# A change to a kernel

A Trainium2 kernel in Tile. Each change is traced through the code before it is run; then its result is given, and at the end why.

## The inputs

From the reference program:

~~~python
D_MODEL = 1024
BATCH = 1
SEQ = 256
DEPTH = 1
D_MIX = D_MODEL
D_CONF = D_MIX // 4
D_ATT = D_MIX // 4
D_SC = D_MIX // 4
D_POOL = D_MIX - D_CONF - D_ATT - D_SC
HEAD_DIM = 64
N_ATT_HEADS = D_ATT // HEAD_DIM
CONF_KERNEL = 31
SC_KERNEL = 3
POOL_WINDOWS = (2, 4, 8, 16)
N_POOL_GROUPS = len(POOL_WINDOWS)
POOL_GROUP_DIM = D_POOL // N_POOL_GROUPS
D_FF = 4 * D_MODEL
D_PLE = 256
Q_BLOCK = 128
EPS = 1e-6
SPLITS = (2 * D_CONF, D_ATT, D_ATT, D_ATT, N_ATT_HEADS, D_SC, D_SC, D_SC, D_POOL)
D_IN = sum(SPLITS)
SPLIT_IDX = tuple(int(s) for s in np.cumsum(SPLITS)[:-1])
DEPTH_2 = 2
N_EVEN = (DEPTH_2 + 1) // 2
N_ODD = DEPTH_2 // 2
ROPE_THETA = 10000.0
MLA_HEADS = 8
MLA_Q_LORA = 384
MLA_KV_LORA = 256
MLA_NOPE = 64
MLA_ROPE = 32
MLA_V = 64
DIFF_HEADS = 4
DIFF_HD = 64
DIFF_V = 2 * DIFF_HD
A_IN = MLA_Q_LORA + MLA_KV_LORA + MLA_ROPE + 2 * DIFF_HEADS * 2 * DIFF_HD + DIFF_HEADS * DIFF_V
A_MIX = MLA_HEADS * MLA_V + DIFF_HEADS * DIFF_V
SSM_HEADS = 8
def setup_inputs(seed=0):
    out = dict(first_inputs(seed))
    for name, value in second_inputs(seed + 1).items():
        if name != "x":
            out[name + "_2"] = value
    return out
def setup_inputs(seed=0):
    import zlib
    import numpy as np
    out = dict(_drawn_inputs(seed))
    spreads = {}
    factors = {'b_forget': 8.0,
     'conf_ln_g': 2.872,
     'conf_ln_b': 7.677,
     'pool_scale': 2.773,
     'g_ple_pre': 5.235,
     'a_q_norm_2': 8.0,
     'a_kv_norm_2': 8.0,
     'a_lq1_2': 5.757,
     'a_lk1_2': 200.0,
     'a_subln_2': 9.11,
     's_conv_b_2': 6.762,
     's_d_2': 200.0,
     's_norm_2': 39.65,
     'h_g_norm_2': 72.714,
     'h_lower_bound_2': 8.0,
     'norm_ffn_2': 5.936,
     'a_lq2_2': 5.433,
     'a_lk2_2': 4.901,
     's_dt_bias_2': 8.0,
     's_a_log_2': 8.0}
    for name, (base, spread) in spreads.items():
        noise = np.random.default_rng([zlib.crc32(name.encode()), seed]).standard_normal(out[name].shape)
        drawn = base * np.exp(spread * noise) if base else spread * noise
        out[name] = jnp.asarray(drawn.astype(out[name].dtype))
    for name, factor in factors.items():
        out[name] = (out[name] * factor).astype(out[name].dtype)
    return out
~~~

## The kernel

This version passes the check below. Parts that the changes do not touch are left out, as marked.

~~~python
from contextlib import ExitStack
import numpy as np
import concourse.bass as bass
import concourse.tile as tile
from concourse import mybir
F32 = mybir.dt.float32
F32R = mybir.dt.float32r
U32 = mybir.dt.uint32
AF = mybir.ActivationFunctionType
ALU = mybir.AluOpType
AX = mybir.AxisListType
P = 128
D = 1024
HD = 512
# ... lines 15 to 26 stand in the diff
def tall(cols, kt, step):
    return [(c, (k, min(k + step, kt))) for c in cols for k in range(0, kt, step)]
def spans(*ends):
# ... lines 30 to 37 stand in the diff
U_ATT = tall(C_ATT, 8, 2)
U_UQ = tall(spans(384, 768), 3, 2)
U_UKV = tall(spans(1024), 2, 1)
# ... lines 41 to 58 left out
class Net:
    def __init__(self, ctx, tc, I, out):
        self.tc, self.nc, self.I, self.out = tc, tc.nc, I, out
        ep = lambda n, b, **k: ctx.enter_context(tc.tile_pool(name=n, bufs=b, **k))
# ... lines 63 to 69 stand in the diff
        for b in range(NB):
# ... lines 71 to 77 stand in the diff
        self.bg = [[], []]
    def late_consts(self):
        nc = self.nc
        self.tri = self.const("tri", [P, P], self.I["c_tri"])
        self.negm = self.const("negm", [P, P], self.I["c_neg"])
        one = self.cst.tile([P, 8], F32, name="one")
        nc.gpsimd.memset(one, 1.0)
        self.ones = one[:, 0:1].to_broadcast([P, P])
        self.mhalf = self.cst.tile([P, 8], F32, name="mhalf")
        nc.gpsimd.memset(self.mhalf, -0.5)
    def const(self, name, shape, src, dt=F32):
# ... lines 89 to 94 left out
    def t(self, tag, shape, dt=F32):
        return self.wk.tile(shape, dt, tag=tag, name=self.name(tag), bufs=self.bufs.get(tag, 1))
    def s(self, n=8, p=P):
        return self.sm.tile([p, n], F32, tag="s", name=self.name("s"))
    def psum(self, tag, shape=(P, 512)):
        return self.ps.tile(list(shape), F32, tag=tag, name=self.name("p" + tag), bufs={"A": 6, "T": 2}[tag])
# ... lines 101 to 105 left out
    def gain(self, name):
        g = self.gp.tile([P, D], F32, tag="g", name=self.name("g"))
        self.nc.sync.dma_start(g, self.I[name].partition_broadcast(P))
        return g
    def pack(self, tag, total, items):
        t = self.t(tag, [P, total])
        o, out = 0, []
        for name, shape, bc in items:
            n = int(np.prod(shape))
            v = t[:, o:o + n]
            o += n
            if name is not None:
                self.nc.sync.dma_start(v, self.I[name].partition_broadcast(P) if bc else self.I[name])
            if len(shape) > 1:
                ax = "abcd"[:len(shape)]
                v = v.rearrange("p (" + " ".join(ax) + ") -> p " + " ".join(ax), **dict(zip(ax, shape)))
            out.append(v)
        assert o <= total, (tag, o, total)
        return out
    def rstd(self, ss, n, N):
        g = self.nc.gpsimd
        m, r = self.s(), self.s()
        g.tensor_scalar(m[:, :n], ss, 1.0 / N, EPS, op0=ALU.mult, op1=ALU.add)
        g.tensor_tensor(r[:, :n], m[:, :n], self.mhalf[:, :n], ALU.pow)
        return r
    def sumsq(self, src, out, scale=1.0):
        j = self.t("t2", [P, src.shape[-1]])
        self.nc.scalar.activation(j, src, AF.Square, scale=scale, accum_out=out)
    def tr4(self, srcs):
        ps = self.psum("T", [P, 4, P])
# ... lines 136 to 142 left out
    def tsplit(self, src, n, hl):
        ps = self.tr4([src[:, i * P:(i + 1) * P] for i in range(n)])
        self.split((hl[0][:, :n, :], hl[1][:, :n, :]), ps[:, :n, :])
# ... lines 146 to 149 left out
    def enter(self, b, h):
        nc = self.nc
# ... lines 152 to 198 stand in the diff
        raw = self.wp.tile([P, SLOT], F32, tag="raw", name=f"raw{i}", bufs=NRAW)
        nc.sync.dma_start(raw[:, :n], src)
        hi = self.wp.tile([P, SLOT], F32R, tag="whi", name=f"whi{i}", bufs=NSPLIT)
# ... lines 202 to 218 left out
    def chunks(self, name, units):
        src = self.I[name]
        o, out = 0, []
        for p in units:
            u = p[-1]
            n = usize(u)
            out.append((src[o:o + P * n].rearrange("(p n) -> p n", p=P), n, p))
            o += P * n
        return out
# ... lines 228 to 291 stand in the diff
    def log1pexp(self, x, n):
        nc = self.nc
        v = nc.vector
        a, u, d, r, z, s2, p, o = (self.s() for _ in range(8))
        v.scalar_tensor_tensor(a[:, :n], x, -1.0, x, op0=ALU.mult, op1=ALU.max)
        nc.scalar.activation(u[:, :n], a[:, :n], AF.Exp, scale=-1.0)
        v.tensor_scalar(d[:, :n], u[:, :n], 2.0, None, op0=ALU.add)
        v.reciprocal(r[:, :n], d[:, :n])
# ... lines 300 to 305 stand in the diff
        v.tensor_tensor(o[:, :n], p[:, :n], z[:, :n], ALU.mult)
        return o
    def soft(self, sc, out, G, scale):
        nc = self.nc
        mx, nm, sm, rs = self.s(), self.s(), self.s(), self.s()
# ... lines 311 to 317 left out
    def keysT(self, S, heads, kb, eng):
        tp = self.tr4([S(h)[:, kb * P:(kb + 1) * P] for h in heads])
# ... lines 320 to 322 left out
    def proj(self, name):
        st = self.st
        def fn(b, pay, w):
            ((c0, c1), (k0, k1)) = pay[0]
            h = c0 // HD
            if k0 == 0:
# ... lines 329 to 335 stand in the diff
        v = nc.vector
        st = self.st
# ... lines 338 to 349 left out
        def conf(b, ps):
# ... lines 351 to 377 left out
            yield
            tp = self.tr4([xn[:, 0:128], xn[:, 128:256]])
# ... lines 380 to 385 stand in the diff
                    nc.tensor.matmul(po[:, m, :], wpw[:, k, m * P:(m + 1) * P], su[:, k, :], start=k == 0, stop=k == 1)
            self.split(self.part(st[b]["ct"][0], 0, 2), po[:, 0:2, :])
        def forget(b, ps):
            c = self.t("t1", [P, 256])
            nc.scalar.activation(c, ps[:, 0:256], AF.Copy, scale=self.R[b])
            st[b]["scc"] = c
# ... lines 392 to 398 stand in the diff
            pc = self.psum("T")
# ... lines 400 to 402 left out
            cq = self.s()
# ... lines 404 to 410 left out
            ckm = self.t("t2", [P, 4, P])
# ... lines 412 to 418 stand in the diff
            q = self.t("t2", [P, 512])
# ... lines 420 to 433 stand in the diff
                w = pss[:, 0:2 * K].rearrange("p (a k) -> p a k", a=2)
                nc.tensor.matmul(w, QT[:, i, :], KTz[:, i, :, 0:K], start=True, stop=True)
                for j in range(2):
                    h = 2 * i + j
                    if b:
                        v.scalar_tensor_tensor(S[:, j, 0:P], w[:, j, 0:P], cq[:, h:h + 1], ck0[:, h, :],
# ... lines 440 to 455 stand in the diff
                for kb in range(b + 1):
                    nc.tensor.matmul(po[o:o + 64, h // 2, :], V[:, kb, h * 64:(h + 1) * 64], PT[kb][:, h, :],
# ... lines 458 to 461 left out
            for g in range(4):
# ... lines 463 to 466 left out
                if b:
# ... lines 468 to 473 stand in the diff
                nc.tensor.matmul(po[o:o + 64, g // 2, :], wpl[o:o + 64, g // 2, :], dT[o:o + 64, g // 2, :],
                                 start=True, stop=True)
            for m in range(2):
                hi, lo = (t[:, 2 + m, :] for t in st[b]["ct"][1])
# ... lines 478 to 480 left out
        def sconv(b, ps):
            tt = self.t("t2", [P, 512])
            v.scalar_tensor_tensor(tt[:, 0:256], ps[:, 0:256], self.R[b], st[b]["scc"], op0=ALU.mult, op1=ALU.mult)
            nc.scalar.activation(tt[:, 256:512], ps[:, 256:512], AF.Copy, scale=self.R[b])
# ... lines 485 to 490 stand in the diff
                v.tensor_scalar(a, cT[:, g, b * P:b * P + P], wsc[:, g, 0:1], None, op0=ALU.mult)
# ... lines 492 to 498 stand in the diff
            (c0, c1), (k0, k1) = pay[0]
# ... lines 500 to 506 left out
            if k1 == 8:
                self.task(b, parts[[c[0] for c in C_IN1].index(c0)](b, ps))
        return fn
# ... lines 510 to 515 stand in the diff
                if k0 == 0:
# ... lines 517 to 528 stand in the diff
                    st[b]["dn", h] = self.psum("A")
                rr = st[b]["r", j]
# ... lines 531 to 537 stand in the diff
        st = self.st
        def fn(b, pay, w):
# ... lines 540 to 560 left out
            if k1 == 8:
                sg = self.t("t2", [P, HD])
# ... lines 563 to 573 stand in the diff
                rr = st[b]["r", j]
                if k0 == 0:
                    st[b]["dn"] = [self.psum("A") for _ in range(2)]
                for h in range(2):
# ... lines 578 to 584 stand in the diff
            ps = st[b]["up"]
# ... lines 586 to 597 stand in the diff
        v = nc.vector
        st = self.st
# ... lines 600 to 602 left out
        DV = self.t("P4b", [P, 2, 512])
        rope, qn, kvn, sub, lv, kpe = self.pack("P6", 1536, [
# ... lines 605 to 642 left out
        def dqk(name):
            def run(b, ps):
                t = self.t("t2", [P, 8, 64])
                rot(t, ps.rearrange("p (n w) -> p n w", n=8), 8, 32, self.R[b], rope[:, b, 64:128], rope[:, b, 128:192])
                yield
                f = t.rearrange("p n w -> p (n w)")
                tp = self.tr4([f[:, i * P:(i + 1) * P] for i in range(4)])
                if name == "q":
                    st[b]["dq"] = self.t("t2", [P, 4, P])
                    nc.scalar.activation(st[b]["dq"], tp, AF.Copy)
# ... lines 653 to 658 stand in the diff
            w = ps[:, 0:G * K].rearrange("p (g k) -> p g k", g=G)
# ... lines 660 to 670 stand in the diff
                                 DKz[:, h, :, 0:K], start=True, stop=True)
# ... lines 672 to 681 stand in the diff
                        nc.tensor.matmul(po[:, i, :], PT[:, 2 * kb + i, :], DV[:, kb, h * P:(h + 1) * P],
                                         start=kb == 0, stop=kb == b)
# ... lines 684 to 701 stand in the diff
            nc.scalar.activation(Q[:, :, 0:64], q[:, :, 0:64], AF.Copy)
            rot(Q[:, :, 64:96], q[:, :, 64:96], 4, 16, 1.0, rope[:, b, 0:32], rope[:, b, 32:64])
            yield
            tp = self.tr4([Q[:, h, :] for h in range(4)])
# ... lines 706 to 708 left out
        def ukv(b, i, ps):
# ... lines 710 to 714 left out
            yield
# ... lines 716 to 721 stand in the diff
            for h0 in range(0, 4, G):
                pss = self.psum("A")
                for h in range(G):
# ... lines 725 to 735 stand in the diff
                for kb in range(b + 1):
# ... lines 737 to 743 stand in the diff
            if name == "in":
                if c0 == 0 and k0 == 0:
                    st[b]["ct"] = [self.xhalf(), self.xhalf()]
                if k0 == 0:
                    st[b]["acc"] = self.psum("A")
                ps = st[b]["acc"][:, :n]
# ... lines 750 to 760 stand in the diff
                if k1 == 3:
# ... lines 762 to 767 stand in the diff
                    self.mm3(st[b]["kv"][h], lambda k: (x[0][:, k, :], x[1][:, k, :]), range(k0, k1), w, 1024, h * HD,
                             h * HD + HD, k0 == 0, k1 == 2)
# ... lines 770 to 772 left out
    def mixer3(self, _):
        nc = self.nc
        v, gp = nc.vector, nc.gpsimd
        st = self.st
# ... lines 777 to 798 left out
        def evict(b, ps):
            t = self.t("t2", [P, 512])
            nc.scalar.activation(t, ps, AF.Copy, scale=self.R[b])
            return [t[:, i * P:(i + 1) * P] for i in range(4)]
        def hf(b, ps):
            t = evict(b, ps)
            yield
# ... lines 806 to 811 stand in the diff
                v.tensor_scalar(T[:, h, :], T[:, h, :], lb[:, 4 + h:5 + h], lb[:, h:h + 1], op0=ALU.mult, op1=ALU.add)
                v.tensor_scalar(k[:, h, :], k[:, h, :], lb[:, 4 + h:5 + h], None, op0=ALU.mult)
# ... lines 814 to 821 stand in the diff
                    nc.tensor.matmul(p[:, h, :], k[:, h, :], q[:, h, :], start=True, stop=True)
                return p
# ... lines 824 to 829 stand in the diff
# ... lines 830 to 834 left out
                t0, t1 = T4[:, :, 0, 0:1], T4[:, :, 1, 0:1]
                v.tensor_tensor(q4[:, :, 1, :], q4[:, :, 1, :], t0.to_broadcast([P, m, n]), ALU.mult)
                gp.tensor_tensor(k4[:, :, 0, :], k4[:, :, 0, :], t1.to_broadcast([P, m, n]), ALU.mult)
# ... lines 838 to 851 stand in the diff
            for h in range(4):
                c = slice(h * P, (h + 1) * P)
# ... lines 854 to 856 left out
            o = self.t("t2", [P, 4, P])
            nc.scalar.activation(o, p, AF.Copy)
# ... lines 859 to 865 stand in the diff
        def hg(b, ps):
# ... lines 867 to 873 stand in the diff
                t = evict(b, ps)
                yield
                tp = self.tr4(t)
                gs = slice(4 * half, 4 * half + 4)
                nc.scalar.activation(XB[:, gs, b, 3:], tp, AF.Copy)
                if b == 0:
                    nc.scalar.activation(XB[:, gs, 1, 0:3], tp[:, :, P - 3:], AF.Copy)
                c = self.t("t2", [P, 4, P])
                for i in range(4):
                    g = 4 * half + i
                    a = c[:, i, :]
# ... lines 885 to 893 stand in the diff
                    nc.scalar.activation(st[b]["xs"], tp.rearrange("p a b -> p (a b)"), AF.Copy)
                    return
                pcb = self.psum("T", [P, 4, P])
                for g in range(2):
                    nc.tensor.matmul(pcb[:, g, :], c[:, g, :], c[:, 2 + g, :], start=True, stop=True)
                st[b]["cbm"] = self.t("t1", [P, 2, P])
                v.tensor_tensor(st[b]["cbm"], pcb[:, 0:2, :], self.tri.unsqueeze(1).to_broadcast([P, 2, P]), ALU.mult)
                if b == 0:
                    gp.tensor_copy(B0, c[:, 0:2, :])
                else:
                    p2 = self.psum("T", [P, 4, P])
                    for g in range(2):
# ... lines 906 to 911 stand in the diff
            nc.scalar.activation(z[:, 0:256], ps[:, 0:256], AF.Silu, scale=self.R[b])
# ... lines 913 to 919 stand in the diff
            gp.memset(ap[:, 8:], 0.0)
            v.tensor_tensor(ap[:, 0:8], dt, ah, ALU.mult)
            p = self.psum("T", [P, 4, P])
# ... lines 923 to 938 stand in the diff
                E = self.t("t2", [P, 4, P])
# ... lines 940 to 943 left out
# ... lines 944 to 949 stand in the diff
# ... lines 950 to 972 left out
        def fin(b, ps):
# ... lines 974 to 990 stand in the diff
            if c0 == 0 and k0 == 0:
                st[b]["ct"] = [self.xhalf(), self.xhalf()]
            if k0 == 0:
                st[b]["acc"] = self.psum("A")
            ps = st[b]["acc"][:, :n]
            self.mm3(ps, self.xof(b), range(k0, k1), w, n, 0, n, k0 == 0, k1 == 8)
# ... lines 997 to 1004 stand in the diff
# ... lines 1005 to 1015 left out
def _chunks(w, units):
    out = []
    for (n0, n1), (k0, k1) in units:
        c = w[k0 * P:k1 * P, n0:n1].reshape(k1 - k0, P, n1 - n0)
        out.append(c.transpose(1, 0, 2).reshape(-1))
    return out
# ... lines 1022 to 1051 left out
def prepare(inp):
    a = {k: np.asarray(v) for k, v in inp.items()}
    o = _consts()
    cat = lambda parts: np.concatenate(parts)
# ... lines 1056 to 1058 left out
    ix = np.r_[0:512, 1796:2052, 1280:1284, 512:1024, 1024:1280, 2052:2308, 1284:1796]
    o["w_in"] = cat(_chunks(w[:, ix], U_IN1))
    o["w_out"] = cat(_chunks(a["w_out"][0], U_SQ))
# ... lines 1062 to 1072 stand in the diff
    for l in range(2):
        o[f"w_ffn2_{l}"] = cat([_chunks(a[names[u[0]]][l], u[2:])[0] for u in ffn2_units()])
# ... lines 1075 to 1091 left out
def kernel(**inputs):
# ... lines 1093 to 1096 left out
    I = {k: nc.dram_tensor(f"in_{k}", v.shape, mybir.dt.from_np(v.dtype), kind="ExternalInput").ap()
# ... lines 1098 to 1103 left out
~~~

## The check

Each version is built for the chip and then run in the instruction-level simulator with its race detector on. The run must end, and the outputs must be finite and agree with the reference within bounds. A version can fail by a data race, a semaphore race, a deadlock, NaN or inf, wrong values, a read of memory that it has not written, or a refusal by the build. The simulator fills memory that was never written with NaN and refuses most reads of bytes that still belong to an earlier tile. Tile gives a tile its slot at its first write; tiles of one tag take their slots in the order in which the code first writes them, while other ready work may be reordered; a deadlock over slots is found when the kernel is built. The race detector takes semaphore waits and drains, with what follows from them, as order. Queue order serves between TensorE's matmuls and transposes, except in the row-tile case below; on another engine it does not order a compute instruction's write after an earlier compute instruction's read, whatever the distance. It also counts as data races, when nothing orders them, two engines on one PSUM bank and 32-partition quadrant, reads included; two matmuls from different row tiles of one tiling mode into one bank and quadrant; and two Pool instructions in which different Q7 cores both read or both write the same 16 partitions, the cores being counted from each operand's start partition. A wait on an engine's compute instruction covers its earlier compute instructions. Most reads of SBUF or PSUM bytes last written under another tensor's name are refused, padding included.

## Change 1, to the kernel above

~~~diff
--- before.py
+++ after.py
@@ -15,12 +15,11 @@
 NB = 2
 EPS = 1e-6
 SLOT = 1024
-NSPLIT = 10
+NSPLIT=7
 NRAW = 4
-LAG = 6
-PUMP = 1
+LAG=4
 XBUFS = 6
-T2BUFS = 12
+T2BUFS=22
 T1BUFS = 8
 def usize(u):
     return (u[0][1] - u[0][0]) * (u[1][1] - u[1][0])
@@ -30,8 +29,8 @@
     return list(zip((0,) + ends[:-1], ends))
 C_IN1 = spans(512, 772, 1284, 1796, 2308)
 C_SQ = spans(512, 1024)
-C_ATT = spans(384, 672, 1184, 1696, 2208)
-C_REC = spans(512, 1024, 1536, 2048, 2560, 2824, 3080, 3592)
+C_ATT = spans(288, 672, 1184, 1696, 2208)
+C_REC = spans(264, 776, 1288, 1800, 2312, 2824, 3080, 3592)
 U_IN1 = tall(C_IN1, 8, 2)
 U_SQ = tall(C_SQ, 8, 2)
 U_PP = tall(spans(1024), 2, 1)
@@ -63,7 +62,7 @@
         self.cst, self.wp, self.hp = ep("cst", 1), ep("wp", 1), ep("hp", 1)
         self.xp, self.gp, self.wk, self.sm = ep("xp", XBUFS), ep("gp", 2), ep("wk", 1), ep("sm", 48)
         self.ps = ep("ps", 1, space=bass.MemoryType.PSUM)
-        self.bufs = {"t2": T2BUFS, "t1": T1BUFS}
+        self.bufs = {"t2": T2BUFS, "t1": T1BUFS, "PT": 2}
         self.n = 0
         nc = self.nc
         self.H = [self.hp.tile([P, D], F32, name=f"H{b}") for b in range(NB)]
@@ -71,7 +70,7 @@
             for h in range(2):
                 c = slice(h * HD, (h + 1) * HD)
                 nc.sync.dma_start(self.H[b][:, c], I["x"][b * P:(b + 1) * P, c])
-        self.g_in = self.gain(LAYERS[0][1])
+        self.g_first = self.gain(LAYERS[0][1])
         self.ident = self.const("ident", [P, P], I["c_ident"])
         self.X = [[None, None], [None, None]]
         self.R, self.SS, self.Q = [None, None], [None, None], [None, None]
@@ -152,47 +151,49 @@
         c = slice(h * HD, (h + 1) * HD)
         if h == 0:
             self.SS[b] = self.s()
-        if self.last:
-            self.sumsq(self.H[b][:, c], self.SS[b][:, h:h + 1])
-        else:
+        li = self.li[b] + 1
+        g = self.gi[li]
+        last = li == self.total_layers
+        if not last:
             xg = self.t("t2", [P, HD])
-            nc.vector.tensor_tensor(xg, self.H[b][:, c], self.g_in[:, c], ALU.mult)
+            nc.vector.tensor_tensor(xg, self.H[b][:, c], g[:, c], ALU.mult)
+            yield
             self.X[b][h] = self.xhalf()
             self.tsplit(xg, 4, self.X[b][h])
-            self.sumsq(self.H[b][:, c], self.SS[b][:, h:h + 1])
+        self.sumsq(self.H[b][:, c], self.SS[b][:, h:h + 1])
         if h == 1:
             ss = self.SS[b]
             nc.gpsimd.tensor_tensor(ss[:, 2:3], ss[:, 0:1], ss[:, 1:2], ALU.add)
             self.R[b] = self.rstd(ss[:, 2:3], 1, D)[:, 0:1]
-            if self.last:
+            if last:
                 for i in range(2):
                     k = slice(i * HD, (i + 1) * HD)
                     y = self.t("t2", [P, HD])
-                    nc.vector.scalar_tensor_tensor(y, self.H[b][:, k], self.R[b], self.g_in[:, k],
-                                                   op0=ALU.mult, op1=ALU.mult)
+                    nc.vector.scalar_tensor_tensor(y, self.H[b][:, k], self.R[b], g[:, k], op0=ALU.mult, op1=ALU.mult)
                     nc.sync.dma_start(self.out[b * P:(b + 1) * P, k], y)
+            yield
     def residual(self, b, h, src):
-        with self.tc.high_priority():
-            c = slice(h * HD, (h + 1) * HD)
-            self.nc.vector.tensor_tensor(self.H[b][:, c], src, self.H[b][:, c], ALU.add)
-            self.enter(b, h)
+        c = slice(h * HD, (h + 1) * HD)
+        self.nc.vector.tensor_tensor(self.H[b][:, c], src, self.H[b][:, c], ALU.add)
+        yield from self.enter(b, h)
     def postnorm(self, b, h, src):
         nc = self.nc
-        with self.tc.high_priority():
-            if h == 0:
-                self.Q[b] = self.s(), src
-            ss, s0 = self.Q[b]
-            self.sumsq(src, ss[:, h:h + 1])
-            if h == 0:
-                return
-            nc.gpsimd.tensor_tensor(ss[:, 2:3], ss[:, 0:1], ss[:, 1:2], ALU.add)
-            r = self.rstd(ss[:, 2:3], 1, D)
-            for i, p in enumerate((s0, src)):
-                c = slice(i * HD, (i + 1) * HD)
-                y = self.t("t2", [P, HD])
-                nc.vector.scalar_tensor_tensor(y, p, r[:, 0:1], self.g_out[:, c], op0=ALU.mult, op1=ALU.mult)
-                nc.vector.tensor_tensor(self.H[b][:, c], self.H[b][:, c], y, ALU.add)
-                self.enter(b, i)
+        if h == 0:
+            self.Q[b] = self.s(), src
+        ss, s0 = self.Q[b]
+        self.sumsq(src, ss[:, h:h + 1])
+        if h == 0:
+            return
+        nc.gpsimd.tensor_tensor(ss[:, 2:3], ss[:, 0:1], ss[:, 1:2], ALU.add)
+        r = self.rstd(ss[:, 2:3], 1, D)
+        g = self.go[self.li[b]]
+        yield
+        for i, p in enumerate((s0, src)):
+            c = slice(i * HD, (i + 1) * HD)
+            y = self.t("t2", [P, HD])
+            nc.vector.scalar_tensor_tensor(y, p, r[:, 0:1], g[:, c], op0=ALU.mult, op1=ALU.mult)
+            nc.vector.tensor_tensor(self.H[b][:, c], self.H[b][:, c], y, ALU.add)
+            yield from self.enter(b, i)
     def load(self, i):
         nc = self.nc
         src, n = self.units[i][1:3]
@@ -228,64 +229,70 @@
     def task(self, b, gen):
         if next(gen, self) is not self:
             self.bg[b].append(gen)
-    def pump(self, b, n):
-        q = self.bg[b]
-        while q and n > 0:
-            if next(q[0], self) is self:
-                q.pop(0)
-            else:
-                n -= 1
+    def pump(self, b):
+        self.bg[b] = [g for g in self.bg[b] if next(g, self) is not self]
     def build(self, phases=99):
         layers = LAYERS[:phases]
-        self.units, ranges = [], []
+        self.units, self.bound = [], set()
         for li, (meth, pre, post, name, units, pool) in enumerate(layers):
-            a = len(self.units)
+            self.bound.add(len(self.units))
             for k, (src, n, pay) in enumerate(self.chunks(name, units)):
                 self.units.append((li, src, n, pay, bool(pool) and k % pool == pool - 1))
-            ranges.append((a, len(self.units)))
-        self.w, self.st = {}, [dict(), dict()]
-        ld, pos = 0, [0, 0]
-        self.last = False
-        def loads(k=0):
+        self.w, self.st, self.made = {}, [dict(), dict()], {}
+        self.gi, self.go = {0: self.g_first}, {}
+        total = len(self.units)
+        pos, freed, ld = [0, 0], 0, 0
+        lay = [-1, -1]
+        def loads(upto):
             nonlocal ld
-            while ld < len(self.units) and ld < min(pos[1] + NSPLIT, 10 ** 9 if k == 0 else k):
+            while ld < min(total, upto):
                 self.load(ld)
                 ld += 1
+        def blocked(b):
+            return pos[b] in self.bound and bool(self.bg[b])
         def step(b):
-            loads()
             i = pos[b]
-            li, src, n, pay = self.units[i][:4]
-            fns[b](b, pay, self.w[i])
+            li = self.units[i][0]
+            if lay[b] != li:
+                lay[b] = li
+                keep = self.st[b].get("ct")
+                self.st[b].clear()
+                self.st[b]["ct"] = keep
+                if b == 0:
+                    self.ahead(layers, li)
+            self.li[b] = li
+            self.made[li](b, self.units[i][3], self.w[i])
             pos[b] += 1
-            self.pump(b, PUMP)
-            self.pump(1 - b, PUMP)
         loads(3)
-        with self.tc.high_priority():
-            self.late_consts()
+        self.late_consts()
+        self.li = [-1, -1]
+        self.total_layers = len(layers)
+        for b in range(NB):
+            for h in range(2):
+                for _ in self.enter(b, h):
+                    pass
+        self.setup(layers, 0)
+        while pos[1] < total:
+            loads(freed + NSPLIT)
+            freed = pos[1]
+            can0 = pos[0] < min(total, ld) and not blocked(0)
+            can1 = pos[1] < pos[0] and not blocked(1)
+            if can1 and (pos[0] - pos[1] >= LAG or not can0):
+                step(1)
+            elif can0:
+                step(0)
             for b in range(NB):
-                for h in range(2):
-                    self.enter(b, h)
-        self.made = {}
-        fns = [None, None]
-        self.setup(layers, 0)
-        for li, (meth, pre, post, name, units, pool) in enumerate(layers):
-            a, z = ranges[li]
-            self.last = li + 1 >= len(layers)
-            self.g_out = self.gain(post) if post else None
-            nxt = layers[li + 1][1] if not self.last else "norm_final_2"
-            if nxt:
-                self.g_in = self.gain(nxt)
-            fns = [self.made[li]] * 2
-            for i in range(a, z):
-                step(0)
-                if i == a + 1:
-                    self.setup(layers, li + 1)
-                if i - LAG >= a:
-                    step(1)
-            self.pump(0, 10 ** 9)
-            while pos[1] < z:
-                step(1)
-            self.pump(1, 10 ** 9)
+                self.pump(b)
+        while self.bg[0] or self.bg[1]:
+            for b in range(NB):
+                self.pump(b)
+    def ahead(self, layers, li):
+        if layers[li][2]:
+            self.go[li] = self.gain(layers[li][2])
+        nxt = layers[li + 1][1] if li + 1 < len(layers) else "norm_final_2"
+        if nxt:
+            self.gi[li + 1] = self.gain(nxt)
+        self.setup(layers, li + 1)
     def setup(self, layers, li):
         if li < len(layers):
             self.made[li] = getattr(self, layers[li][0])(*layers[li][3:4])
@@ -300,6 +307,7 @@
         v.tensor_tensor(z[:, :n], u[:, :n], r[:, :n], ALU.mult)
         v.tensor_tensor(s2[:, :n], z[:, :n], z[:, :n], ALU.mult)
         v.tensor_scalar(p[:, :n], s2[:, :n], 1.0 / 17, None, op0=ALU.mult)
+        yield
         for k in (15, 13, 11, 9, 7, 5, 3):
             v.scalar_tensor_tensor(p[:, :n], p[:, :n], 1.0 / k, s2[:, :n], op0=ALU.add, op1=ALU.mult)
         v.tensor_scalar(p[:, :n], p[:, :n], 2.0, 2.0, op0=ALU.mult, op1=ALU.add)
@@ -329,7 +337,7 @@
                 st[b]["o"] = self.psum("A")
             self.mm3(st[b]["o"], self.xof(b, st[b]["ct"]), range(k0, k1), w, HD, 0, HD, k0 == 0, k1 == 8)
             if k1 == 8:
-                (self.postnorm if self.g_out is not None else self.residual)(b, h, st[b]["o"])
+                self.task(b, (self.postnorm if self.li[b] in self.go else self.residual)(b, h, st[b]["o"]))
         return fn
     def mixer1(self, _):
         nc = self.nc
@@ -380,6 +388,7 @@
             su = self.t("t1", [P, 2, P])
             for g in range(2):
                 nc.scalar.activation(su[:, g, :], tp[:, g, :], AF.Silu, scale=lng[:, g:g + 1], bias=lnb[:, g:g + 1])
+            yield
             po = self.psum("T", [P, 4, P])
             for m in range(2):
                 for k in range(2):
@@ -392,7 +401,7 @@
             f = self.s()
             v.scalar_tensor_tensor(f[:, 0:4], ps[:, 256:260], self.R[b], bfg, op0=ALU.mult, op1=ALU.add)
             yield
-            l = self.log1pexp(f[:, 0:4], 4)
+            l = yield from self.log1pexp(f[:, 0:4], 4)
             lf = lf0 if b == 0 else self.s()
             v.scalar_tensor_tensor(lf[:, 0:4], f[:, 0:4], 0.0, l[:, 0:4], op0=ALU.min, op1=ALU.subtract)
             yield
@@ -412,7 +421,8 @@
             v.tensor_tensor(ckm, pk, self.negm.unsqueeze(1).to_broadcast([P, 4, P]), ALU.subtract)
             if b == 0:
                 nc.scalar.activation(ck0, pk, AF.Copy)
-            st[b]["cq"], st[b]["ckm"] = cq, ckm
+            st[b]["cq", b], st[b]["ckm"] = cq, ckm
+            yield
         def qk(b, ps):
             r8 = self.s()
             nc.gpsimd.tensor_scalar(r8[:, 0:1], self.R[b], 0.125, None, op0=ALU.mult)
@@ -420,14 +430,17 @@
             nc.scalar.activation(q[:, 0:256], ps[:, 0:256], AF.Copy, scale=r8[:, 0:1])
             nc.scalar.activation(q[:, 256:512], ps[:, 256:512], AF.Copy, scale=self.R[b])
             yield
+            while ("cq", b) not in st[b]:
+                yield
             tp = self.tr4([q[:, i * P:(i + 1) * P] for i in range(4)])
             QT = self.t("t1", [P, 2, P])
             nc.scalar.activation(QT, tp[:, 0:2, :], AF.Copy)
             v.tensor_copy(KTz[0:64, :, 0, b * P:(b + 1) * P], tp[0:64, 2:4, :])
             v.tensor_copy(KTz[64:128, :, 1, b * P:(b + 1) * P], tp[64:128, 2:4, :])
             K = (b + 1) * P
-            cq, ckm = st[b]["cq"], st[b]["ckm"]
-            st[b]["S"] = []
+            cq, ckm = st[b]["cq", b], st[b]["ckm"]
+            yield
+            SS = []
             for i in range(2):
                 pss = self.psum("A")
                 S = self.t("t2", [P, 2, K])
@@ -440,16 +453,22 @@
                                                op0=ALU.add, op1=ALU.subtract)
                     v.scalar_tensor_tensor(S[:, j, b * P:K], w[:, j, b * P:K], cq[:, h:h + 1], ckm[:, h, :],
                                            op0=ALU.add, op1=ALU.subtract)
+                yield
                 rs = self.soft(S, S, 2, 1.0)
                 for j in range(2):
                     v.tensor_scalar(S[:, j, :], S[:, j, :], rs[:, j:j + 1], None, op0=ALU.mult)
-                st[b]["S"].append(S)
-                yield
+                SS.append(S)
+                yield
+            st[b]["S"] = SS
         def vpool(b, ps):
             nc.scalar.activation(V[:, b, :], ps, AF.Copy, scale=self.R[b])
             yield
+            while "S" not in st[b]:
+                yield
+            yield
             S = st[b]["S"]
             PT = [self.keysT(lambda h: S[h // 2][:, h % 2, :], range(4), kb, "av"[kb]) for kb in range(b + 1)]
+            yield
             po = self.psum("T", [P, 4, P])
             for h in range(4):
                 o = (h % 2) * 64
@@ -468,6 +487,7 @@
                     nc.tensor.matmul(dst, V[:, 0, vs], band[:, 2, g, :], start=False, stop=True)
             dT = self.t("t1", [P, 2, P])
             nc.scalar.activation(dT, pd[:, 0:2, :], AF.Copy)
+            yield
             po = self.psum("T", [P, 4, P])
             for g in range(4):
                 o = (g % 2) * 64
@@ -485,6 +505,8 @@
             yield
             tp = self.tr4([tt[:, i * P:(i + 1) * P] for i in range(4)])
             nc.scalar.activation(cT[:, :, 2 + b * P:2 + (b + 1) * P], tp[:, 0:2, :], AF.Copy)
+            bT = self.t("t1", [P, 2, P])
+            nc.scalar.activation(bT, tp[:, 2:4, :], AF.Copy)
             acc = self.t("t1", [P, 2, P])
             for g in range(2):
                 a = acc[:, g, :]
@@ -492,7 +514,8 @@
                 for j in range(1, 3):
                     v.scalar_tensor_tensor(a, cT[:, g, b * P + j:b * P + j + P], wsc[:, g, j:j + 1], a,
                                            op0=ALU.mult, op1=ALU.add)
-            v.tensor_tensor(acc, tp[:, 2:4, :], acc, ALU.mult)
+            yield
+            v.tensor_tensor(acc, bT, acc, ALU.mult)
             self.split(self.part(st[b]["ct"][1], 0, 2), acc)
         parts = (conf, forget, qk, vpool, sconv)
         def fn(b, pay, w):
@@ -510,6 +533,14 @@
     def ffn1(self, _):
         nc = self.nc
         st = self.st
+        def act(b, j, ps):
+            y = self.t("t2", [P, HD])
+            nc.scalar.activation(y, ps, AF.Relu, scale=self.R[b])
+            nc.scalar.activation(y, y, AF.Square)
+            yield
+            rr = self.t("t2", [P, 4, P], F32R), self.t("t2", [P, 4, P], F32R)
+            self.tsplit(y, 4, rr)
+            st[b]["r", j] = rr
         def fn(b, pay, w):
             kind, j, ((c0, c1), (k0, k1)) = pay
             if kind == "up":
@@ -517,12 +548,7 @@
                     st[b]["up"] = self.psum("A")
                 self.mm3(st[b]["up"], self.xof(b), range(k0, k1), w, HD, 0, HD, k0 == 0, k1 == 8)
                 if k1 == 8:
-                    y = self.t("t2", [P, HD])
-                    nc.scalar.activation(y, st[b]["up"], AF.Relu, scale=self.R[b])
-                    nc.scalar.activation(y, y, AF.Square)
-                    rr = self.t("t2", [P, 4, P], F32R), self.t("t2", [P, 4, P], F32R)
-                    self.tsplit(y, 4, rr)
-                    st[b]["r", j] = rr
+                    self.task(b, act(b, j, st[b]["up"]))
             else:
                 h = c0 // HD
                 if k0 == 0:
@@ -531,7 +557,7 @@
                 self.mm3(st[b]["dn", h], lambda k: (rr[0][:, k - 4 * j, :], rr[1][:, k - 4 * j, :]), range(k0, k1), w,
                          HD, 0, HD, k0 == 0, k1 == 32)
                 if k1 == 32:
-                    self.postnorm(b, h, st[b]["dn", h])
+                    self.task(b, self.postnorm(b, h, st[b]["dn", h]))
         return fn
     def ple(self, _):
         nc = self.nc
@@ -563,11 +589,19 @@
                 nc.scalar.activation(sg, st[b]["acc"], AF.Sigmoid, scale=self.R[b])
                 h = c0 // HD
                 nc.vector.tensor_tensor(sg, st[b]["pp"][h], sg, ALU.mult)
-                self.postnorm(b, h, sg)
+                self.task(b, self.postnorm(b, h, sg))
         return fn
     def ffn2(self, _):
         nc = self.nc
         st = self.st
+        def act(b, j, ps):
+            y = self.t("t2", [P, HD])
+            nc.scalar.activation(y[:, 0:256], ps[:, 0, :], AF.Silu, scale=self.R[b])
+            nc.vector.scalar_tensor_tensor(y[:, 256:512], ps[:, 1, :], self.R[b], y[:, 0:256], op0=ALU.mult, op1=ALU.mult)
+            yield
+            rr = self.t("t1", [P, 2, P], F32R), self.t("t1", [P, 2, P], F32R)
+            self.tsplit(y[:, 256:512], 2, rr)
+            st[b]["r", j] = rr
         def fn(b, pay, w):
             kind, j, ((c0, c1), (k0, k1)) = pay
             if kind == "dn":
@@ -578,7 +612,7 @@
                     self.mm3(st[b]["dn"][h], lambda k: (rr[0][:, k - 2 * j, :], rr[1][:, k - 2 * j, :]), range(k0, k1), w,
                              1024, h * HD, h * HD + HD, k0 == 0, k1 == 22)
                     if k1 == 22:
-                        self.residual(b, h, st[b]["dn"][h])
+                        self.task(b, self.residual(b, h, st[b]["dn"][h]))
                 return
             if kind == "gate" and k0 == 0:
                 st[b]["up"] = self.psum("A", [P, 2, 256])
@@ -586,12 +620,7 @@
             self.mm3(ps[:, int(kind == "up"), :], self.xof(b), range(k0, k1), w, 256, 0, 256, k0 == 0, k1 == 8)
             if kind == "gate" or k1 < 8:
                 return
-            y = self.t("t2", [P, HD])
-            nc.scalar.activation(y[:, 0:256], ps[:, 0, :], AF.Silu, scale=self.R[b])
-            nc.vector.scalar_tensor_tensor(y[:, 256:512], ps[:, 1, :], self.R[b], y[:, 0:256], op0=ALU.mult, op1=ALU.mult)
-            rr = self.t("t1", [P, 2, P], F32R), self.t("t1", [P, 2, P], F32R)
-            self.tsplit(y[:, 256:512], 2, rr)
-            st[b]["r", j] = rr
+            self.task(b, act(b, j, ps))
         return fn
     def mixer2(self, _):
         nc = self.nc
@@ -653,6 +682,7 @@
                 else:
                     v.tensor_copy(DKz[0:64, :, 0, b * P:(b + 1) * P], tp[0:64, :, :])
                     nc.scalar.activation(DKz[64:128, :, 1, b * P:(b + 1) * P], tp[64:128, :, :], AF.Copy)
+                    st[b]["dk"] = 1
             return run
         def probs(b, ps, G, scale):
             K = (b + 1) * P
@@ -660,11 +690,12 @@
             v.tensor_tensor(w[:, :, b * P:K], w[:, :, b * P:K], self.negm.unsqueeze(1).to_broadcast([P, G, P]), ALU.add)
             S = self.t("t2", [P, G, K])
             return S, self.soft(w, S, G, scale)
-        def diff(b, ps):
-            nc.scalar.activation(DV[:, b, :], ps, AF.Copy, scale=self.R[b])
+        def dsc(b):
+            while "dq" not in st[b] or "dk" not in st[b]:
+                yield
             yield
             K = (b + 1) * P
-            od = self.t("t2", [P, 4, P])
+            st[b]["ds"] = []
             for h in range(4):
                 pss = self.psum("A")
                 nc.tensor.matmul(pss[:, 0:2 * K].rearrange("p (g k) -> p g k", g=2), st[b]["dq"][:, h, :],
@@ -672,10 +703,22 @@
                 S, rs = probs(b, pss, 2, 64 ** -0.5)
                 r2 = self.s()
                 nc.gpsimd.tensor_tensor(r2[:, 0:1], rs[:, 1:2], lam[:, 1:2], ALU.mult)
-                PT = self.t("t2", [P, 4, P])
+                yield
+                yield
+                PT = self.t("PT", [P, 4, P])
                 tp = self.tr4([S[:, i, kb * P:(kb + 1) * P] for kb in range(b + 1) for i in range(2)])
                 m = 2 * (b + 1)
                 self.copy("av"[h % 2], PT[:, :m, :], tp[:, :m, :])
+                st[b]["ds"].append((PT, rs, r2))
+                yield
+        def diff(b, ps):
+            nc.scalar.activation(DV[:, b, :], ps, AF.Copy, scale=self.R[b])
+            yield
+            od = self.t("t2", [P, 4, P])
+            for h in range(4):
+                while len(st[b]["ds"]) <= h:
+                    yield
+                PT, rs, r2 = st[b]["ds"][h]
                 po = self.psum("T", [P, 4, P])
                 for i in range(2):
                     for kb in range(b + 1):
@@ -684,18 +727,22 @@
                 t = self.t("t1", [P, P])
                 nc.scalar.activation(t, po[:, 1, :], AF.Copy, scale=r2[:, 0:1])
                 v.scalar_tensor_tensor(od[:, h, :], po[:, 0, :], rs[:, 0:1], t, op0=ALU.mult, op1=ALU.add)
-                yield
+                if h % 2:
+                    yield
             ss = self.s()
             for h in range(4):
                 self.sumsq(od[:, h, :], ss[:, h:h + 1])
             r = self.rstd(ss[:, 0:4], 4, P)
+            yield
             for h in range(4):
                 v.scalar_tensor_tensor(od[:, h, :], od[:, h, :], r[:, h:h + 1], sub, op0=ALU.mult, op1=ALU.mult)
+            yield
             yield
             tp = self.tr4([od[:, h, :] for h in range(4)])
             hi, lo = st[b]["ct"][1]
             nc.scalar.activation(hi, tp, AF.Copy, scale=0.8)
             v.scalar_tensor_tensor(lo, tp, 0.8, hi.bitcast(F32), op0=ALU.mult, op1=ALU.subtract)
+            yield
         def uq(b, i, ps):
             q = ps.rearrange("p (h e) -> p h e", e=96)
             Q = self.t("t2", [P, 4, 96])
@@ -716,6 +763,9 @@
             tp = self.tr4([Kt[:, h, :] for h in range(4)])
             self.copy("av"[i], KT[:, 4 * i:4 * i + 4, b * P:(b + 1) * P], tp[0:96])
             yield
+            while ("q", i) not in st[b]:
+                yield
+            yield
             K = (b + 1) * P
             G = 4 // (b + 1)
             S = []
@@ -725,11 +775,14 @@
                     nc.tensor.matmul(pss[:, h * K:(h + 1) * K], st[b]["q", i][:, h0 + h, :], KT[:, 4 * i + h0 + h, 0:K],
                                      start=True, stop=True)
                 s, rs = probs(b, pss, G, 96 ** -0.5)
+                yield
                 for h in range(G):
                     v.tensor_scalar(s[:, h, :], s[:, h, :], rs[:, h:h + 1], None, op0=ALU.mult)
                     S.append(s[:, h, :])
                 yield
+            yield
             PT = [self.keysT(lambda h: S[h], range(4), kb, "av"[kb]) for kb in range(b + 1)]
+            yield
             po = self.psum("T", [P, 4, P])
             for h in range(4):
                 o = (h % 2) * 64
@@ -737,7 +790,7 @@
                     nc.tensor.matmul(po[o:o + 64, h // 2, :], V[:, kb, 4 * i + h, :], PT[kb][:, h, :],
                                      start=kb == 0, stop=kb == b)
             self.split(self.part(st[b]["ct"][0], 2 * i, 2 * i + 2), po[:, 0:2, :])
-        parts = (cqn, ckvn, dqk("q"), dqk("k"), diff)
+        parts = (ckvn, cqn, dqk("k"), dqk("q"), diff)
         def fn(b, pay, w):
             name, i, ((c0, c1), (k0, k1)) = pay
             n = c1 - c0
@@ -750,11 +803,13 @@
                 self.mm3(ps, self.xof(b), range(k0, k1), w, n, 0, n, k0 == 0, k1 == 8)
                 if k1 == 8:
                     self.task(b, parts[i](b, ps))
+                    if i == 3:
+                        self.task(b, dsc(b))
             elif name == "uq":
                 if k0 == 0:
                     st[b]["acc"] = self.psum("A")
                     while "cq" not in st[b]:
-                        self.pump(b, 1)
+                        self.pump(b)
                 ps = st[b]["acc"][:, :n]
                 x = st[b]["cq"]
                 self.mm3(ps, lambda k: (x[0][:, k, :], x[1][:, k, :]), range(k0, k1), w, n, 0, n, k0 == 0, k1 == 3)
@@ -762,6 +817,8 @@
                     self.task(b, uq(b, i, ps))
             else:
                 if k0 == 0:
+                    while "ckv" not in st[b]:
+                        self.pump(b)
                     st[b]["kv"] = [self.psum("A") for _ in range(2)]
                 x = st[b]["ckv"]
                 for h in range(2):
@@ -806,6 +863,7 @@
             q, k, T, sT = self.pack("P8b", 2048, [(None, (4, P), 0)] * 4)
             st[b]["hg"] = q, k, T, sT
             tp = self.tr4(t)
+            st[b]["f"] = 1
             nc.scalar.activation(T, tp, AF.Sigmoid)
             nc.scalar.activation(k, tp, AF.Sigmoid, scale=-1.0)
             for h in range(4):
@@ -814,8 +872,11 @@
         def hq(b, ps):
             t = evict(b, ps)
             yield
+            while "f" not in st[b]:
+                yield
             q, k, T, sT = st[b]["hg"]
             nc.scalar.activation(q, self.tr4(t), AF.Silu)
+            yield
             def scores(k):
                 p = self.psum("A", [P, 4, P])
                 for h in range(4):
@@ -824,6 +885,7 @@
             p = scores(k)
             v.tensor_tensor(sT, p, self.ident.unsqueeze(1).to_broadcast([P, 4, P]), ALU.mult)
             v.tensor_tensor(q, q, T, ALU.mult)
+            yield
             flat = lambda a: a.rearrange("p h t -> p (h t)")
             for i in range(7):
                 n = 1 << i
@@ -838,14 +900,19 @@
                 if i < 6:
                     gp.tensor_tensor(t0, t0, t1, ALU.mult)
                 yield
+                yield
             if b == 0:
                 gp.tensor_copy(K0, k)
             else:
                 p = scores(K0)
                 st[b]["sO"] = self.t("t2", [P, 4, P])
                 nc.scalar.activation(st[b]["sO"], p, AF.Copy)
+            st[b]["lv"] = 1
         def hi(b, ps):
             nc.scalar.activation(V[:, b, :], ps, AF.Copy, scale=self.R[b])
+            yield
+            while "lv" not in st[b]:
+                yield
             yield
             sT = st[b]["hg"][3]
             p = self.psum("T", [P, 4, P])
@@ -859,7 +926,9 @@
             ss = self.s()
             for h in range(4):
                 self.sumsq(o[:, h, :], ss[:, h:h + 1])
+            yield
             r = self.rstd(ss[:, 0:4], 4, P)
+            yield
             for h in range(4):
                 v.scalar_tensor_tensor(o[:, h, :], o[:, h, :], r[:, h:h + 1], hgn, op0=ALU.mult, op1=ALU.mult)
             st[b]["o4"] = o
@@ -867,7 +936,10 @@
             g = self.t("t2", [P, 512])
             nc.scalar.activation(g, ps, AF.Silu, scale=self.R[b])
             yield
+            while "o4" not in st[b]:
+                yield
             v.tensor_tensor(g, g, st[b]["o4"].rearrange("p a b -> p (a b)"), ALU.mult)
+            yield
             self.tsplit(g, 4, st[b]["ct"][1])
         def conv(half):
             def run(b, ps):
@@ -885,9 +957,9 @@
                     v.tensor_scalar(a, XB[:, g, b, 0:P], cw[:, g, 0:1], cb[:, g:g + 1], op0=ALU.mult, op1=ALU.add)
                     for j in range(1, 4):
                         v.scalar_tensor_tensor(a, XB[:, g, b, j:j + P], cw[:, g, j:j + 1], a, op0=ALU.mult, op1=ALU.add)
-                    if i % 2:
-                        yield
+                    yield
                 nc.scalar.activation(c, c, AF.Silu)
+                yield
                 if half == 0:
                     tp = self.tr4([c[:, i, :] for i in range(4)])
                     st[b]["xs"] = self.t("t2", [P, 512])
@@ -906,6 +978,7 @@
                         nc.tensor.matmul(p2[:, g, :], B0[:, g, :], c[:, 2 + g, :], start=True, stop=True)
                     st[b]["cbo"] = self.t("t1", [P, 2, P])
                     nc.scalar.activation(st[b]["cbo"], p2[:, 0:2, :], AF.Copy)
+                st[b]["cbd"] = 1
             return run
         def ssd(b, ps):
             z = st[b]["z"] = self.t("t2", [P, 512])
@@ -913,7 +986,7 @@
             xd, dt = self.s(), self.s()
             v.scalar_tensor_tensor(xd, ps[:, 256:264], self.R[b], dtb, op0=ALU.mult, op1=ALU.add)
             yield
-            l = self.log1pexp(xd, 8)
+            l = yield from self.log1pexp(xd, 8)
             v.scalar_tensor_tensor(dt, xd, 0.0, l, op0=ALU.max, op1=ALU.add)
             yield
             ap = self.t("t1", [P, P])
@@ -923,16 +996,21 @@
             nc.tensor.matmul(p[:, 0, :], ap, self.tri, start=True, stop=True)
             AT = self.t("t1", [P, P])
             nc.scalar.activation(AT, p[:, 0, :], AF.Copy)
+            yield
             p2 = self.psum("T", [P, 4, P])
             nc.tensor.transpose(p2[:, 0, :], AT, self.ident)
             Aq = self.s()
             v.tensor_copy(Aq, p2[:, 0, 0:8])
+            while "xs" not in st[b]:
+                yield
             xs = st[b]["xs"].rearrange("p (h e) -> p h e", e=64)
             xh = self.t("t2", [P, 8, 64])
             gp.tensor_tensor(xh, xs, dt.unsqueeze(2).to_broadcast([P, 8, 64]), ALU.mult)
             xf = xh.rearrange("p h e -> p (h e)")
             y = self.t("t2", [P, 8, 64])
             gp.tensor_tensor(y, xs, dsk.unsqueeze(2).to_broadcast([P, 8, 64]), ALU.mult)
+            while "cbd" not in st[b]:
+                yield
             dc = self.s()
             for g in range(2):
                 pb = self.psum("A", [P, 4, P])
@@ -944,6 +1022,7 @@
                 if b == 0:
                     v.tensor_tensor(dc[:, 4 * g:4 * g + 4], pb[:, :, P - 1], Aq[:, 4 * g:4 * g + 4], ALU.subtract)
                 nc.scalar.activation(E, E, AF.Exp)
+                yield
                 v.tensor_tensor(E, E, st[b]["cbm"][:, g, :].unsqueeze(1).to_broadcast([P, 4, P]), ALU.mult)
                 yield
                 py = self.psum("A", [P, 2, 2, P])
@@ -974,17 +1053,24 @@
             z = st[b]["z"]
             nc.scalar.activation(z[:, 256:512], ps, AF.Silu, scale=self.R[b])
             yield
+            while "y" not in st[b]:
+                yield
+            yield
             y = st[b]["y"]
             gp.tensor_tensor(y, y, z, ALU.mult)
+            yield
             ss = self.s()
             for g in range(2):
                 self.sumsq(y[:, g * 256:(g + 1) * 256], ss[:, g:g + 1])
             r = self.rstd(ss[:, 0:2], 2, 256)
+            yield
             for g in range(2):
                 c = slice(g * 256, (g + 1) * 256)
                 v.scalar_tensor_tensor(y[:, c], y[:, c], r[:, g:g + 1], snm[:, c], op0=ALU.mult, op1=ALU.mult)
+            yield
             self.tsplit(y, 4, st[b]["ct"][0])
-        parts = (hf, hq, hi, conv(0), conv(1), ssd, fin, hg)
+            yield
+        parts = (ssd, hf, hq, conv(0), conv(1), hi, fin, hg)
         def fn(b, pay, w):
             (c0, c1), (k0, k1) = pay[0]
             n = c1 - c0
@@ -997,8 +1083,8 @@
             if k1 == 8:
                 self.task(b, parts[[c[0] for c in C_REC].index(c0)](b, ps))
         return fn
-W_ATT = [("in", i, u) for i, c in enumerate(C_ATT) for u in tall([c], 8, 2)]
-W_ATT += [("uq", u[0][0] // 384, u) for u in U_UQ] + [("ukv", 0, u) for u in U_UKV]
+W_ATT = [[("in", i, u) for u in tall([c], 8, 2)] for i, c in enumerate(C_ATT)]
+W_ATT = sum(W_ATT[:3], []) + [("ukv", 0, u) for u in U_UKV] + [("uq", u[0][0] // 384, u) for u in U_UQ] + sum(W_ATT[3:], [])
 W_PLE = [("proj", u) for u in U_PP] + [("gate", u) for u in U_SQ]
 one = lambda us: [(u,) for u in us]
 LAYERS = [
@@ -1062,11 +1148,12 @@
     f = [_chunks(a["w_up" if u[0] == "up" else "w_down"][0], u[2:])[0] for u in ffn1_units()]
     o["w_ffn1"] = cat(f)
     o["w_ple"] = cat(_chunks(a["w_ple_proj"][0], U_PP) + _chunks(a["w_ple_gate"][0], U_SQ))
-    o["w_attn"] = cat(_chunks(a["a_w_in_2"][0], U_ATT) + _chunks(a["a_w_uq_2"][0], U_UQ)
-                      + _chunks(a["a_w_ukv_2"][0], U_UKV))
+    ix = np.r_[384:672, 0:384, 1184:1696, 672:1184, 1696:2208]
+    m = {"in": a["a_w_in_2"][0][:, ix], "uq": a["a_w_uq_2"][0], "ukv": a["a_w_ukv_2"][0]}
+    o["w_attn"] = cat([_chunks(m[u[0]], u[2:])[0] for u in W_ATT])
     o["w_attn_out"] = cat(_chunks(a["a_w_out_2"][0], U_SQ))
     w = a["s_w_in_2"][0]
-    ix = np.r_[2056:2568, 1544:2056, 2568:3080, 512:1024, 1024:1536, 0:256, 1536:1544, 256:512, 3080:3592]
+    ix = np.r_[0:256, 1536:1544, 2056:2568, 1544:2056, 512:1024, 1024:1536, 2568:3080, 256:512, 3080:3592]
     o["w_rec"] = cat(_chunks(w[:, ix], U_REC))
     o["w_rec_out"] = cat(_chunks(a["s_w_out_2"][0], U_SQ))
     names = {"gate": "ffn_gate_2", "up": "ffn_up_2", "dn": "ffn_down_2"}
~~~

### Trace

1. Hunks in order.
- Constants: `NSPLIT=7`, `LAG=4`, `T2BUFS=22`. `PUMP` is removed.
- `C_ATT` and `C_REC` are reordered.
- Tag "PT" with 2 slots is added. `g_in` becomes `g_first`.
- `enter`, `residual` and `postnorm` become generators with yields. `high_priority` goes.
- `pump` advances every pending generator of a block once.
- `build` becomes one loop across layer borders, with `blocked`, `ahead` and `st[b].clear()`.
- `log1pexp` yields.
- mixer1: flags `("cq", b)` and `"S"`, and copy `bT`.
- ffn1/ffn2: `act` tasks.
- mixer2: `dsc` is split from `diff`, with flags `dq`, `dk`, `ds`, `("q", i)`.
- mixer3: flags `f`, `lv`, `o4`, `xs`, `cbd`, `y`, and a new `parts` order.
- `W_ATT` and `prepare` are permuted to match.

2. Space. A t2 slot is 512 fp32 = 2048 bytes, so ten more are 20480 bytes. PT adds 2 × 2048 = 4096. Growth is 24576 bytes. Tag `whi` loses 3 × 4096 = 12288 bytes. The low half's tag stands in left-out lines; if it follows NSPLIT, another 12288 go and the sum is zero. No certain overflow follows.

3. Do the column permutations agree with the parts? `C_ATT` widths are 288, 384, 512, 512, 512; `np.r_[384:672, 0:384, 1184:1696, 672:1184, 1696:2208]` gives ckv+kpe, cq, dk, dq, dv, matching `(ckvn, cqn, dqk("k"), dqk("q"), diff)`. `C_REC` widths are 264, 512, 512, 512, 512, 512, 256, 512, and the index list gives z-low+dt, hf, hq, conv0, conv1, hi, z-high, hg, matching `(ssd, hf, hq, conv(0), conv(1), hi, fin, hg)`. Chunk order follows `W_ATT` on both sides.

4. Can a generator be left unfinished when its result is needed? `blocked(b)` holds a block at a layer's first unit until `bg[b]` is empty, so `st[b].clear()` drops nothing in use. An `act` task yields once, and the pump after that same step finishes it, so `st[b]["r", j]` exists before the next unit. `postnorm` with h == 0 returns at once and is not appended. In `enter`, the first half's sum of squares precedes the second half's add, because the list order holds. These close.

5. Gains: pool `gp` has 2 slots, and block 0 requests `go[li+1]` and `gi[li+2]` while block 1 may still use `go[li]` and `gi[li+1]`. Those DMAs wait. Block 1's rest of layer li does not read them, and its weights were loaded earlier in the code (`loads(freed + NSPLIT)` reaches past the border). No cycle.

6. PT, 2 slots. Call T the iteration where block 0 ends its "in" column 3. In steady state steps alternate. `dsc` of block 0 writes PT0 at T+3, PT1 at T+6 and PT2 at T+9; `diff` starts at T+8 and reads PT0 and PT1 in that pump, since it yields only on odd h. PT2 is read in the pump that writes it, as `dsc` stands earlier in the list. Block 1 starts `dsc` at T+7 and writes its PT0 at T+10, when only that one and block 0's PT3 (T+12) are live. Block 1's `diff` starts at T+12. The two slots suffice.

7. PSUM tag "T" has 2 slots (`{"A": 6, "T": 2}`). Which tiles of it can stay occupied? In mixer1, `bT` copies the transposed half before the new yield, so nothing is held there. In mixer3, `hf` runs `tp = self.tr4(t)` and then `nc.scalar.activation(T, tp, AF.Sigmoid)`, where T is part of `self.pack("P8b", 2048, ...)`. So `tp` is held until the P8b tile has a slot.

8. How many slots has "P8b"? `pack` calls `self.t(tag, [P, total])`, and `t` takes `bufs=self.bufs.get(tag, 1)`. `self.bufs` now holds "t2", "t1" and "PT" only, so P8b has one slot. Each block makes its own P8b tile in `hf`; block 1's cannot be written until every access to block 0's is done.

9. Who accesses block 0's P8b tile last? `hi` does: `sT = st[b]["hg"][3]`, followed by `p = self.psum("T", [P, 4, P])` and the loop over heads; the matmuls themselves are left out, but sT has no other printed use in `hi` than as their operand. With 4 units per column, the new order ends ssd at unit 4, hf at 8, hq at 12, conv0 at 16, conv1 at 20 and hi at 24. Formerly hf, hq and hi ended at 4, 8 and 12.

10. Middle trips of the new loop, counting block 0's finished units with block 1 about 4 behind:
- Block 0 at about 12: block 1 has finished 8, its `hf` passes its first yield and emits `tr4` into a T slot, then the sigmoid into P8b of block 1. That write waits for the release of block 0's P8b.
- Block 0 at about 16: block 1 has finished 12. Its `hq` finds `"f"` in `st[1]` (a Python flag set when `hf` was traced, not when it ran) and emits `nc.scalar.activation(q, self.tr4(t), AF.Silu)`. Its transpose takes a T slot too, and its activation writes the same waiting P8b tile.
- Block 0 at 24: only now does its `hi` task start, and its `p` of tag "T" is first written after both those T tiles.

11. Could reordering rescue it? Tiles of one tag are first written in code order, so block 0's `hi` cannot take a T slot ahead of block 1's `hf` and `hq` tiles. Earlier T tiles drain, and then those two fill both slots. Both are freed only by activations into block 1's P8b tile; that needs block 0's P8b tile released, which needs block 0's `hi`, whose `p` needs a T slot. The circle is closed. Block 0's `conv` transposes, traced after them, stall behind it as well.

12. Was the same circle in the passing order? There block 0's `hi` ended at unit 12, with a lag of 6, while block 1's `hq` ended when block 0 stood at about 14. Block 1's `hf` could hold one T slot, and `hi` could go through the other. Moving `hi` behind both conv columns, with a lag of 4, removes that room. Could block 1 be delayed enough? A gap of more than 12 units would be needed, and `loads(freed + NSPLIT)` limits block 0's lead to about 7.

13. Remaining places, briefly: block 0's halo and state writes (KTz, XB, B0, K0) are traced before block 1's reads, as block 0 starts earlier and is pumped first. Live t2 and t1 counts in mixer3 involve left-out lines and are not settled.

14. Weighing: the slot cycle among P8b (1 slot), PSUM "T" (2 slots) and block 0's `hi` holds on every schedule and would be found when the kernel is built, before any simulation. No other printed fault comes ahead of it. The forecast is a deadlock.

Verdict before the run: it deadlocks (chance of passing: 7 in 100).

### Result

The version deadlocked.

~~~text
DeadlockException: Deadlock detected!
Tile P8b_896_6873 (needed by I-6879, InstActivation from kernel.py::867) is waiting for a slot of tag 'P8b' of pool 'wk' (bufs=1); all of that tag's slots are held by P8b_886_6766.
Tile whi221_7115 (needed by I-7117, InstActivation from kernel.py::204) is waiting for a slot of tag 'whi' of pool 'wp' (bufs=7); all of that tag's slots are held by whi214_6843, whi215_6861, whi216_6905, whi217_6944, whi218_6974, whi219_7004, whi220_7063.
Tile pT_910_7042 (needed by I-7043, InstMatmult from kernel.py::137) is waiting for a slot of tag 'T' of pool 'ps' (bufs=2); all of that tag's slots are held by pT_897_6874, pT_907_7016.
Tile raw225_7322 (needed by I-7323, InstDMACopy from kernel.py::201) is waiting for a slot of tag 'raw' of pool 'wp' (bufs=4); all of that tag's slots are held by raw221_7113, raw222_7160, raw223_7212, raw224_7274.
If the tiles on a line above must be live at the same time, raise bufs= for their tag or give some of them another tag.
  line 1187, in kernel: with tile.TileContext(nc) as tc, ExitStack() as ctx:
~~~

## Trying a fix

Steps 7 to 11 found this fault. On the message's first line, P8b_896_6873 of block 1 waits while P8b_886_6766 of block 0 holds the only slot. On its third line, pT_897_6874 and likely the transpose of `hq`, pT_907_7016, fill "T", so `hi` of block 0 cannot finish. A repair must trace block 1's P8b writes after that `hi`.

~~~diff
--- before.py
+++ after.py
@@ -861,4 +861,6 @@
             t = evict(b, ps)
             yield
+            while b and "o4" not in st[0]:
+                yield
             q, k, T, sT = self.pack("P8b", 2048, [(None, (4, P), 0)] * 4)
             st[b]["hg"] = q, k, T, sT
~~~

Block 1's `hf` now makes its P8b and T tiles only after block 0's `hi` has set "o4"; `hq` follows through "f". Block 0 sets it near unit 26, before its state is cleared, and needs nothing of block 1's tasks. No space is added. Two evicted t2 tiles stay live longer, by a rough count about 17 of 22. Left-out lines or a hidden later fault, such as the xp slots at the layer border, remain the risk. Chance of passing: 68 in 100.

The patched version passed the check.

The pass confirms that block 1's `hf` and `hq`, once held back until "o4", close no slot cycle; it does not confirm the rough t2 count or how small the patch could be, and no chip ran it. "A repair must trace" is too strong: a second "P8b" slot, untested here, would also break the circle if other space were freed for its 8192 bytes. The patch cures the fault. With one "P8b" slot block 1's chain had to wait for block 0's last use of `sT` in any case; the patch holds its tracing back two yields past that use. Naming pT_907_7016 rested on left-out lines.

## Why change 1 failed

Two facts decide the case. By the check's text, tiles of one tag are first written in code order. By `self.bufs.get(tag, 1)`, "P8b" has one slot. Writes that wait for that slot therefore must not hold both "T" slots while the last reader of the earlier tile still needs one. Before the change, `hi` stood ahead of both `conv` columns, closer behind `hq`, and that order passed.

On a chip. The build stops while the instructions are being ordered, so no program exists and nothing reaches a chip.

The trace in hindsight. The forecast was right, by the right cause. Steps 8 to 11 decided it: one P8b slot, two "T" slots, and `hi` behind both. The message prints the P8b and "T" waits, but the tile waiting in "T" is a matmul's that likely belongs to a `conv` transpose and precedes the `hi` tile in order.

Step 9 rested on left-out lines for the matmuls of `hi`. Step 12 weighs a larger gap in units; the patched version leaves the units alone and holds back only block 1's tasks. Step 13's open t2 count is settled only so far: the pass shows that 22 "t2" slots suffice even with block 1's two evicted tiles kept longer.

To carry over. When a reorder moves the last reader of a one-slot tile behind later tasks of the other block, check which tiles of other tags that block's waiting writers hold, and whether the last reader, or what it waits for, needs a slot of one of those tags.
